# A change to a kernel

A Trainium2 kernel in raw Bass. Each change is traced through the code before it is run; then its result is given, and at the end why.

## The inputs

From the reference program:

~~~python
D_MODEL = 1024
BATCH = 1
SEQ = 256
DEPTH = 2
DEC_BATCH = 8
DEC_SEQ = 1
PAST_LEN = 2048
PAGE_SIZE = 128
N_EVEN = (DEPTH + 1) // 2
N_ODD = DEPTH // 2
MIX_WIDTH = D_MODEL
GLA_HEADS = 4
GLA_VALUE = MIX_WIDTH // 2
GLA_DV = GLA_VALUE // GLA_HEADS
GLA_DK = GLA_DV // 2
GLA_LOWRANK = 16
GATE_NORMALIZER = 16.0
GLA_CHUNK = 64
CONV_CH = MIX_WIDTH - GLA_VALUE
CONV_K = 3
IN0_WIDTHS = (GLA_HEADS * GLA_DK, GLA_HEADS * GLA_DK, GLA_VALUE, GLA_VALUE, GLA_LOWRANK,
              CONV_CH, CONV_CH, CONV_CH)
IN0_DIM = sum(IN0_WIDTHS)
S5_WIDTH = D_MODEL
S5_GROUP = 16
S5_GROUPS = S5_WIDTH // S5_GROUP
S5_STATE = 64
D_FF = 11 * 256
N_EXPERTS = 8
TOP_K = 2
D_FF_EXPERT = 7 * D_MODEL // 2
EPS = 1e-6
kernel_name = "hybrid_gla_shortconv_s5_moe_decode_step"
~~~

The reference program's inputs, by name, type and shape:

~~~text
x_prompt: float32 [1, 256, 1024]
x_sample: float32 [8, 1, 1024]
c_prompt: float32 [1, 1024]
c_sample: float32 [8, 1024]
state_gla: float32 [8, 1, 4, 64, 128]
state_conv: float32 [8, 1, 2, 512]
state_s5_re: float32 [8, 1, 64, 64]
state_s5_im: float32 [8, 1, 64, 64]
w_ada: float32 [2, 1024, 6144]
b_ada: float32 [2, 6144]
g_norm: float32 [2, 4, 1024]
w_in0: float32 [1, 1024, 3088]
w_gate_up: float32 [1, 16, 256]
b_gate_up: float32 [1, 256]
g_head_norm: float32 [1, 128]
w_conv: float32 [1, 3, 512]
w_out0: float32 [1, 1024, 1024]
w_ffn_gate: float32 [1, 1024, 2816]
w_ffn_up: float32 [1, 1024, 2816]
w_ffn_down: float32 [1, 2816, 1024]
w_in1: float32 [1, 1024, 1024]
s5_a_re: float32 [1, 64, 64]
s5_a_im: float32 [1, 64, 64]
s5_log_dt: float32 [1, 64]
s5_b_re: float32 [1, 64, 64, 16]
s5_b_im: float32 [1, 64, 64, 16]
s5_c_re: float32 [1, 64, 16, 64]
s5_c_im: float32 [1, 64, 16, 64]
s5_d: float32 [1, 64, 16]
w_glu: float32 [1, 1024, 2048]
w_router: float32 [1, 1024, 8]
w_exp_gate: float32 [1, 8, 1024, 3584]
w_exp_up: float32 [1, 8, 1024, 3584]
w_exp_down: float32 [1, 8, 3584, 1024]
~~~

## The kernel

This version passes the check below. Parts that the changes do not touch are left out, as marked.

~~~python
from contextlib import ExitStack
import numpy as np
import concourse.bass as bass
from concourse import mybir
ALU = mybir.AluOpType
ACT = mybir.ActivationFunctionType
AX = mybir.AxisListType
F32 = mybir.dt.float32
F32R = mybir.dt.float32r
I32 = mybir.dt.int32
P = 128
D = 1024
KT = D // P
TP = 256
NS = 8
T = TP + NS
NC = 1 + NS
# ... lines 18 to 21 left out
FF = 2816
FT = FF // P
EXPERTS = 8
FFE = 3584
W = 512
NCHK = FFE // W
S5T = 32
EPS = 1e-6
PIECE = KT * W
RING = 3
HALF = PIECE // 2
# ... lines 33 to 40 left out
N_IN0 = 24
IN0_COLS = [0, 512, 1024, 1552, 2064, 2576]
GLR_COL = 1536
TILES, _n = {}, 0
for _name, _count in (("ada0", 12), ("glr", 1), ("in0", N_IN0), ("ada1a", 4), ("gla", H), ("out0", KT),
# ... lines 46 to 53 stand in the diff
                 s5_d, w_glu, w_router, w_exp_gate, w_exp_up, w_exp_down,
                 y_prompt, y_sample, gla_prompt, conv_prompt, s5_re_prompt, s5_im_prompt,
                 gla_sample, conv_sample, s5_re_sample, s5_im_sample):
    with ExitStack() as ctx:
        ctx.enter_context(nc.allow_non_contiguous_dma(reason="small vectors and states"))
        def sb(name, shape, dt=F32):
            return ctx.enter_context(nc.sbuf_tensor(name, shape, dt))
        def sem(name):
            return ctx.enter_context(nc.semaphore(name))
        ring = [sb(f"ring{i}", [P, PIECE]) for i in range(RING)]
        w_hi = [sb(f"w_hi{i}", [P, HALF], F32R) for i in range(3)]
        w_lo = [sb(f"w_lo{i}", [P, HALF], F32R) for i in range(3)]
        parts = sb("parts", [P, 2 * KT * T], F32R)
        xT = sb("xT", [P, KT, T])
        hT = sb("hT", [P, KT, T])
        fT = sb("fT", [P, KT, T])
# ... lines 70 to 82 left out
        modrow = sb("modrow", [NC, W])
# ... lines 84 to 92 left out
        bank = [ctx.enter_context(nc.psum_tensor(f"bank{i}", [P, W], F32)) for i in range(8)]
        row_bank, ms_bank = bank[5], bank[6]
        def tile_bank(n):
            return bank[0 if TILES["ada1b"] <= n < TILES["glu"] else n % 4]
# ... lines 97 to 102 left out
        def view(at, *shape, rows=P):
            assert at + int(np.prod(shape)) <= ARENA
            return shaped(arena[0:rows, at:at + int(np.prod(shape))], shape)
        sq_flat = sq[:, :, :].rearrange("p a b -> p (a b)")
        fT_flat = fT[:, :, :].rearrange("p a b -> p (a b)")
# ... lines 108 to 111 left out
        xrow = view(0, 3, D)
        crow = view(3072, D, rows=NC)
# ... lines 114 to 117 left out
        v_tok = view(V * T, 2, W)
# ... lines 119 to 121 left out
        attn = view(6600, 2, W)
# ... lines 123 to 135 left out
        vs_tok = hT[0:NS, 0:2, :].rearrange("p a b -> p (a b)")[:, 0:512]
        hid = view(0, FT, T)
        silu_g = view(FT * T, 4, T)
        up_c = view((FT + 4) * T, 4, T)
# ... lines 140 to 143 left out
        c_pad = view(4928, 2, W)
        xri = [view(at, 2, T) for at in (5952, 6480, 12080)]
        c_raw = view(7920, 2, KT * 64)
        bb = view(8944, 2, W)
        b_raw = view(9968, 2, W)
        s_in = view(9968, 2, NS, S5T)
        s_out = view(9968 + W, 2, NS, S5T)
# ... lines 151 to 159 left out
        zg_sig = view(5952, 4, T)
        out_rows = view(11568, 2, P, rows=S5T)
        s_out_rows = view(11824, 4, P)
        x_tok = view(0, 3, D)
        def two(at, *shape):
            n = int(np.prod(shape))
            return [shaped(parts[:, at + n * i:at + n * i + n], shape) for i in range(2)]
        xg = two(0, KT, P)
        g_act = view(4096, 2, W)
        h_act = view(5120, 2, W)
        h_t = [two(2048 + 2 * W * i, W) for i in range(2)]
        y_job = view(7168, 2, W)
# ... lines 172 to 175 left out
        before = view(9352, P)
# ... lines 177 to 189 left out
        earlier = view(10344, EXPERTS, EXPERTS)
# ... lines 191 to 194 left out
        over_e = view(10472, EXPERTS)
        lot_base = view(10480, 16)
        lot_expert = view(10496, 16)
        over_tmp = view(10512, 16)
        over_base = view(10528, 1)
# ... lines 200 to 205 stand in the diff
            sem(n) for n in ("consts_ready", "v_step", "p_step", "a_step", "t_step"))
        start_t, start_copied, cs_ready = (sem(n) for n in ("start_t", "start_copied", "cs_ready"))
        acc_full, acc_free, row_t, mod_ready = (sem(n) for n in ("acc_full", "acc_free", "row_t", "mod_ready"))
        sq_ready, ms_ready, inv_ready, rstd_ready, h_ready, x_ready = (
            sem(n) for n in ("sq_ready", "ms_ready", "inv_ready", "rstd_ready", "h_ready", "x_ready"))
        z_full, z_copied, gate_parts, b_ready, exps_ready, kd_ready, qk_ready = (
            sem(n) for n in ("z_full", "z_copied", "gate_parts", "b_ready", "exps_ready", "kd_ready", "qk_ready"))
        tok_full, tok_copied, att_full, att_masked, ds_full, s_ready = (
            sem(n) for n in ("tok_full", "tok_copied", "att_full", "att_masked", "ds_full", "s_ready"))
        spread_ready, kv_full, kv_added, mixed_o, mixed_y, conv_u = (
            sem(n) for n in ("spread_ready", "kv_full", "kv_added", "mixed_o", "mixed_y", "conv_u"))
        osq_ready, oms_ready, oinv_ready, orstd_ready = (
            sem(n) for n in ("osq_ready", "oms_ready", "oinv_ready", "orstd_ready"))
        s5_loaded, c_raw_loaded, s5_rows_ready, exp_ready, trig_ready, s5_cols_t, s5_cols = (
            sem(n) for n in ("s5_loaded", "c_raw_loaded", "s5_rows_ready", "exp_ready", "trig_ready", "s5_cols_t",
                             "s5_cols"))
        bb_ready, pads_ready, tr_full, tr_copied = (sem(n) for n in ("bb_ready", "pads_ready", "tr_full", "tr_copied"))
        whole_turns, turn_ready, table_ready, bu_full, bu_used, w_ready, z_ready, xre_ready, xim_ready, y_full, y_used = (
            sem(n) for n in ("whole_turns", "turn_ready", "table_ready", "bu_full", "bu_used", "w_ready", "z_ready",
                             "xre_ready", "xim_ready", "y_full", "y_used"))
        last_copied, gelu_ready, s5_t, s5_out, glu_ready, s5_stored = (
            sem(n) for n in ("last_copied", "gelu_ready", "s5_t", "s5_out", "glu_ready", "s5_stored"))
        logits_full, logits_copied, lg_full, xt_full, xt_copied, moe_consts, lg_ready, sel_ready, pos_full, jobs_ready = (
            sem(n) for n in ("logits_full", "logits_copied", "lg_full", "xt_full", "xt_copied", "moe_consts",
                             "lg_ready", "sel_ready", "pos_full", "jobs_ready"))
        first_half_used, hi_ready, lo_ready = (sem(n) for n in ("first_half_used", "hi_ready", "lo_ready"))
        gath_full, xg_hi_ready, xg_lo_ready, gate_full, up_full, g_ready, h_act_ready, ht_full, ht_hi_ready, ht_lo_ready, down_done = (
            sem(n) for n in ("gath_full", "xg_hi_ready", "xg_lo_ready", "gate_full", "up_full", "g_ready", "h_act_ready",
                             "ht_full", "ht_hi_ready", "ht_lo_ready", "down_done"))
        y_ready, pick_ready, pickw_ready, spread_full, spread_copied, back_full, back_added = (
            sem(n) for n in ("y_ready", "pick_ready", "pickw_ready", "spread_full", "spread_copied",
                             "back_full", "back_added"))
        outs_t, outs_copied, y_stored = sem("outs_t"), sem("outs_copied"), sem("y_stored")
        hid_ready, out_done = sem("hid_ready"), sem("out_done")
        def columns(w, c0, n=W):
            return w[:, c0:c0 + n].rearrange("(k p) n -> p k n", p=P), KT, n
        pieces = [columns(w_ada[0], W * i) for i in range(12)]
        pieces += [columns(w_in0[0], c) for c in IN0_COLS]
        pieces += [columns(w_ada[1], W * i) for i in range(4)]
        pieces += [columns(w_out0[0], W * i) for i in range(2)]
        for i in range(0, FF, W):
            n = min(W, FF - i)
            pieces += [columns(w_ffn_gate[0], i, n), columns(w_ffn_up[0], i, n)]
        for i in range(4):
            for half in range(2):
                rows = w_ffn_down[0][half * FF // 2:(half + 1) * FF // 2, 256 * i:256 * i + 256]
                pieces.append((rows.rearrange("(k p) n -> p k n", p=P), FT // 2, 256))
        pieces += [columns(w_in1[0], W * i) for i in range(2)]
        pieces += [columns(w_ada[1], W * i) for i in range(4, 12)]
        for i in range(2):
# ... lines 256 to 264 stand in the diff
            return ring[i % RING][:, 0:k * n].rearrange("p (k n) -> p k n", n=n)
        NPIECES = len(pieces)
        DENSE_HALVES = 0
        kinds = [("gate", 0), ("up", 0)]
        for c in range(1, NCHK):
            kinds += [("gate", c), ("up", c), ("down", c - 1)]
# ... lines 271 to 281 stand in the diff
            return NH * j + DENSE_HALVES + h + 1
        def half_free(eng, j, h):
            kind, c = kinds[h // 2]
            if h % 2 == 0:
                eng.wait_ge(first_half_used, EXPERT_PIECES * j + h // 2 + 1)
# ... lines 287 to 300 stand in the diff
            with eng.Fori(0, EXPERTS) as j:
                body(j)
            eng.wait_ge(jobs_ready, 2)
            more = eng.value_load(tabi[0:1, 0:1], min_val=0, max_val=OVER)
            with eng.If(more > 0):
                with eng.Fori(0, more) as k:
                    body(k + EXPERTS)
            return more + EXPERTS
        block = ctx.enter_context(nc.Block())
        @block.sync
        def _(sp):
            for i, (src, k, n) in enumerate(pieces):
# ... lines 313 to 356 stand in the diff
                else:
                    sp.dma_start(y_sample[:, 0, :], x_tok[0:NS, b, :]).then_inc(y_stored, 16)
            sp.wait_ge(y_stored, 48)
        @block.gpsimd
        def _(pool):
# ... lines 362 to 370 left out
            pool.memset(mean_d[:, :], 1.0 / D)
# ... lines 372 to 396 left out
            pool.wait_ge(acc_free, TILES["in0"] + N_IN0)
            u = pT[:, CH_C:CH_C + 4, :]
            tmp = pT[:, CH_H:CH_H + 4, :]
            y = hT[:, 4:8, :]
# ... lines 401 to 428 left out
            for i, src in enumerate((s5_a_re, s5_a_im)):
                pool.dma_start(s5_rows[:, i, :], src[0].rearrange("(t g) p -> t (g p)", g=2)).then_inc(s5_loaded, 16)
            pool.dma_start(log_dt[:, 0:2], s5_log_dt[0].rearrange("(t g) -> t g", g=2)).then_inc(s5_loaded, 16)
            for i, src in enumerate((s5_b_re, s5_b_im)):
                pool.dma_start(b_raw[:, i, :].rearrange("q (t i) -> q t i", i=16),
                               src[0].rearrange("(t g) p i -> (g p) t i", g=2)).then_inc(s5_loaded, 16)
            for i, src in enumerate((state_s5_re, state_s5_im)):
                pool.dma_start(s_rows[:, i, :].rearrange("q (h n) -> q h n", h=2),
                               src.rearrange("(h s) n (t g) p -> (s n t) h (g p)", h=2, g=2)).then_inc(s5_loaded, 16)
# ... lines 438 to 440 left out
            for i, src in enumerate((s5_c_re, s5_c_im)):
                pool.dma_start(c_raw[:, i, :].rearrange("q (k p) -> q k p", p=64),
                               src[0].rearrange("(k g) i p -> (g i) k p", g=8)).then_inc(c_raw_loaded, 16)
            pool.wait_ge(c_raw_loaded, 32)
            pool.wait_ge(bb_ready, 1)
            pool.wait_ge(acc_full, TILES["down"] + KT)
# ... lines 447 to 459 left out
            def rotate_re(j):
# ... lines 461 to 464 left out
                pool.tensor_tensor(x[:, 0, 0:TP], x[:, 0, 0:TP], wk[:, 1, :], ALU.subtract).then_inc(xre_ready, 1)
            pads(0)
            for j in range(S5T + 1):
                if j < S5T:
# ... lines 469 to 471 left out
                    pool.tensor_tensor(wk[:, 2, :], wk[:, 2, :], wk[:, 3, :], ALU.subtract).then_inc(w_ready, 1)
# ... lines 473 to 482 left out
            pool.wait_ge(glu_ready, KT)
# ... lines 484 to 504 left out
        def _(act):
# ... lines 506 to 515 left out
            for at, src in ((0, g_norm.rearrange("l j (t p) -> (l j t) p", p=P)),
# ... lines 517 to 520 left out
                act.dma_start(rawB[at:at + src.shape[0], :], src).then_inc(vec_loaded, 16)
# ... lines 522 to 524 left out
            def evac(out, func=ACT.Copy, rows=P, n=T, **more):
                act.wait_ge(acc_full, tile[0] + 1)
                act.activation(out, tile_bank(tile[0])[0:rows, 0:n], func, **more).then_inc(acc_free, 1)
                tile[0] += 1
            def ada(i):
                if i:
                    act.wait_ge(row_t, i)
                evac(modrow[:, :], rows=NC, n=W)
            def norm(src):
                act.activation(sq[:, :, :], src[:, :, :], ACT.Square).then_inc(sq_ready, 1)
# ... lines 535 to 539 left out
            def last_states(j):
                act.wait_ge(xre_ready, j + 1)
                act.wait_ge(xim_ready, j + 1)
                act.activation(s_last[:, :, j], xri[j % 3][:, :, TP - 1], ACT.Copy)
                act.activation(s_out[:, :, :, j], xri[j % 3][:, :, TP:T], ACT.Copy).then_inc(last_copied, 1)
            act.wait_ge(start_t, 1)
            act.activation(csT[:, :, :].rearrange("p k c -> p (k c)"), bank[4][:, 0:KT * NC], ACT.Silu)\
# ... lines 547 to 551 left out
            evac(pT[0:LOWRANK, GLR, :], rows=LOWRANK)
            for t in range(N_IN0):
                if t < K_:
                    evac(pT[:, t, :], scale=0.125)
                elif OG <= t < CH_H:
                    evac(pT[:, t, :], ACT.Silu)
                else:
                    evac(pT[:, t, :])
# ... lines 560 to 574 left out
            for h in range(H):
                evac(oT[:, h, :])
            act.wait_ge(acc_free, TILES["gla"] + H)
# ... lines 578 to 580 left out
            act.wait_ge(kv_added, 2 * H)
            act.wait_ge(out_done, 16 * 12)
            for t in range(KT):
                evac(fT[:, t, :])
            act.wait_ge(acc_free, TILES["out0"] + KT)
# ... lines 586 to 597 stand in the diff
                    act.activation(R("mag"), R("dr"), ACT.Exp).then_inc(exp_ready, 1)
                    act.wait_ge(s5_rows_ready, 2)
                    act.activation(R("sin"), R("turns"), ACT.Sin, scale=TWO_PI)
                    step(act.activation(R("cos"), R("turns"), ACT.Abs))
                    act.activation(R("cos"), R("cos"), ACT.Sin, scale=-TWO_PI, bias=half_pi[0:S5T, :])\
                        .then_inc(trig_ready, 1)
            for t in range(KT):
                evac(fT[:, t, :])
            act.wait_ge(acc_free, TILES["down"] + KT)
            norm(fT)
            act.wait_ge(x_ready, 3)
            norm(xT)
            for t in range(KT):
                evac(uT[:, t, :])
            def copies(k):
                for n in range(3):
# ... lines 614 to 618 left out
                    act.activation(out, bank[7][:, 0:out.shape[1]], ACT.Copy).then_inc(tr_copied, 1)
# ... lines 620 to 657 left out
            act.activation(hT[:, :, :], hT[:, :, :], ACT.Gelu_apprx_tanh).then_inc(gelu_ready, 1)
            for i in range(2):
                act.wait_ge(s5_t, i + 1)
                if i == 0:
                    act.activation(out_rows.rearrange("q a b -> q (a b)"), bank[1][0:S5T, 0:256], ACT.Copy)\
                        .then_inc(s5_out, 1)
# ... lines 664 to 674 stand in the diff
            norm(xT)
            act.wait_ge(logits_full, 1)
            act.activation(logits_t, bank[7][0:EXPERTS, 0:T], ACT.Copy).then_inc(logits_copied, 1)
            for n in range(6):
                rows = P if n < 4 else NS
                act.wait_ge(xt_full, n + 1)
                if n >= 4:
                    act.wait_ge(moe_consts, 1)
                act.activation(x_tok[0:rows, n // 2, W * (n % 2):W * (n % 2) + W], bank[n % 4][0:rows, :], ACT.Copy)\
# ... lines 684 to 686 left out
            def xg_hi(j):
                for half in range(2):
                    act.wait_ge(gath_full, 2 * j + half + 1)
                    act.activation(xg[0][:, 4 * half:4 * half + 4, :].rearrange("q a b -> q (a b)"),
                                   bank[7 if half == 0 else 2][:, :], ACT.Copy).then_inc(xg_hi_ready, 1)
# ... lines 692 to 694 left out
            def job(j):
                def ht_hi(c):
                    act.wait_ge(ht_full, NCHK * j + c + 1)
                    act.activation(h_t[c % 2][0], bank[6][:, :], ACT.Copy).then_inc(ht_hi_ready, 1)
                for m, (kind, c) in enumerate(kinds):
                    for h in (2 * m, 2 * m + 1):
                        half_free(act, j, h)
                        split_hi(act, *half_after(j, h))
                    if kind == "gate":
                        if c >= 2:
                            act.wait_ge(h_act_ready, NCHK * j + c - 1)
                        act.activation(g_act[:, c % 2, :], bank[2 * (c % 2)][:, :], ACT.Silu).then_inc(g_ready, 1)
# ... lines 707 to 714 stand in the diff
            njobs = for_jobs(act, job)
            act.wait_ge(back_added, KT * njobs + KT)
            norm(fT)
        @block.vector
        def _(dve):
# ... lines 720 to 732 left out
            def coefs(l, part, which):
                g = [bview(vecB[:, (4 * l + 2 * part + j) * KT:(4 * l + 2 * part + j + 1) * KT], [P, KT, NC], 2)
                     for j in range(2)]
                at = 24 * part
                if which == "pre":
                    step(dve.scalar_tensor_tensor(out=coefA[2 * l + part][:, :, :], in0=modT[l][:, at + 8:at + 16, :],
                                                  scalar=1.0, in1=g[0], op0=ALU.add, op1=ALU.mult))
                else:
                    step(dve.tensor_tensor(coefG[2 * l + part][:, :, :], modT[l][:, at + 16:at + 24, :], g[1],
# ... lines 742 to 748 left out
            def pre(l, part):
# ... lines 750 to 752 left out
                for k in range(KT):
                    dve.tensor_scalar(hT[:, k, 0:TP], sq[:, k, 0:TP], A[:, k, 0:1], B[:, k, 0:1], ALU.mult, ALU.add)
                step(dve.tensor_tensor(hT[:, :, TP:T], sq[:, :, TP:T], A[:, :, 1:NC], ALU.mult))
                dve.tensor_tensor(hT[:, :, TP:T], hT[:, :, TP:T], B[:, :, 1:NC], ALU.add).then_inc(h_ready, 1)
            def post(l, part):
                inverse()
                G = coefG[2 * l + part]
                step(dve.tensor_tensor(sq[:, :, :], fT[:, :, :], bview(rstd[:, :], [P, KT, T], 1), ALU.mult))
# ... lines 761 to 783 left out
            step(dve.scalar_tensor_tensor(out=z_gate, in0=e_pos, scalar=0.0, in1=e_neg, op0=ALU.min, op1=ALU.subtract))
# ... lines 785 to 789 left out
            for a in range(2):
                b4 = b_cum[:, a, 0:TP].rearrange("p (c t) -> p c t", t=CH)
                ins = dve.tensor_tensor(e_dec[:, a, :].rearrange("p (c t) -> p c t", t=CH),
                                        b4[:, :, CH - 1:CH].broadcast_to([P, NCH, CH]), b4, ALU.subtract)
# ... lines 794 to 814 left out
            for c in range(NCH):
                src = bank[(4, 6, 7, 4)[c]]
# ... lines 817 to 819 left out
                for h in range(H):
                    rows, a = slice(64 * (h % 2), 64 * (h % 2) + 64), h // 2
                    new, add = s_chunk[rows, c, a, :], src[rows, P * h:P * h + P]
# ... lines 823 to 849 left out
            for h in range(H):
                src = bank[5][:, 128:128 + T] if h == 3 else bank[(6, 7, 4)[h]][:, 0:T]
                ins = dve.tensor_scalar(head_rstd[:, h, :], src, 1.0 / P, EPS, ALU.mult, ALU.add)
# ... lines 853 to 856 left out
            dve.scalar_tensor_tensor(out=hT[:, 0:H, :], in0=oT, scalar=vecB[:, 78:79], in1=pT[:, OG:OG + 4, :],
# ... lines 858 to 863 left out
            def prepare(part):
                V = dve
                if part == 0:
# ... lines 867 to 872 left out
                    step(V.tensor_scalar(R("tmp"), R("th"), MAGIC, MAGIC, ALU.add, ALU.subtract))
                    step(V.tensor_tensor(R("turns"), R("th"), R("tmp"), ALU.subtract))
                    step(V.tensor_scalar(R("hi"), R("turns"), 3072.0, 3072.0, ALU.add, ALU.subtract))
                    V.tensor_tensor(R("lo"), R("turns"), R("hi"), ALU.subtract).then_inc(s5_rows_ready, 1)
# ... lines 877 to 880 left out
                else:
# ... lines 882 to 888 left out
                    step(V.tensor_tensor(R("fre"), R("fre"), R("tmp"), ALU.add))
                    V.tensor_tensor(R("fim"), R("abim"), R("are"), ALU.mult)
                    step(V.tensor_tensor(R("tmp"), R("cos"), R("aim"), ALU.mult))
                    step(V.tensor_tensor(R("fim"), R("fim"), R("tmp"), ALU.subtract))
# ... lines 893 to 899 stand in the diff
                if t == 12:
                    prepare(1)
            dve.wait_ge(s5_cols_t, 1)
            dve.tensor_copy(cols.rearrange("q a b -> q (a b)"), bank[7][:, 0:256]).then_inc(s5_cols, 1)
# ... lines 904 to 911 left out
            dve.tensor_tensor(new[0], new[0], raw[1], ALU.subtract)
# ... lines 913 to 921 left out
            dve.tensor_tensor(s_in[:, 0, :, :], s_in[:, 0, :, :], s_out[:, 0, :, :], ALU.subtract)
# ... lines 923 to 929 left out
            def rest(j):
                dve.wait_ge(whole_turns, j + 1)
                t = turn[j % 2]
                step(dve.scalar_tensor_tensor(out=t, in0=steps_t, scalar=cols[:, 6, j:j + 1], in1=t,
                                              op0=ALU.mult, op1=ALU.subtract))
# ... lines 935 to 963 left out
            def s5_y(k):
                dve.wait_ge(y_full, 4 * k + 4)
                dve.scalar_tensor_tensor(out=hT[:, k, :], in0=uT[:, k, :], scalar=vecB[:, 79 + k:80 + k],
# ... lines 967 to 983 left out
            mod_rows(22)
            mod_rows(23)
            dve.wait_ge(mod_ready, 24)
            coefs(1, 0, "post")
# ... lines 988 to 994 stand in the diff
            pre(1, 1)
            dve.memset(fT[:, :, :], 0.0)
            dve.wait_ge(moe_consts, 1)
            dve.wait_ge(lg_full, 1)
# ... lines 999 to 1005 left out
            dve.tensor_tensor(ex, lg, bview(m_tok, [P, 3, EXPERTS], 2), ALU.subtract).then_inc(lg_ready, 1)
# ... lines 1007 to 1024 left out
            def picks(j):
                for b in range(3):
                    ins = dve.tensor_scalar(pick[:, b, :], slots, job_slot[:, b, bass.ds(j, 1)], None, ALU.is_equal)
# ... lines 1028 to 1036 left out
            step(dve.tensor_tensor(over_at, over_pos, over_f, ALU.subtract))
            for k in range(OVER):
# ... lines 1039 to 1048 left out
                step(dve.tensor_scalar(job_slot[:, :, EXPERTS + k], m_tok, over_base, None, ALU.subtract))
# ... lines 1050 to 1053 left out
            def xg_lo(j):
                for half in range(2):
                    dve.wait_ge(xg_hi_ready, 2 * j + half + 1)
                    hi, lo = (xg[i][:, 4 * half:4 * half + 4, :].rearrange("q a b -> q (a b)") for i in range(2))
                    dve.tensor_tensor(lo, bank[7 if half == 0 else 2][:, :], hi.bitcast(F32), ALU.subtract)\
                        .then_inc(xg_lo_ready, 1)
# ... lines 1060 to 1062 left out
            def back(j):
                for k in range(KT):
                    dve.wait_ge(back_full, KT * j + k + 1)
                    dve.tensor_tensor(fT[:, k, :], fT[:, k, :], bank[7 - k % 2][:, 0:T], ALU.add).then_inc(back_added, 1)
            def job(j):
                def ht_lo(c):
                    dve.wait_ge(ht_hi_ready, NCHK * j + c + 1)
                    dve.tensor_tensor(h_t[c % 2][1], bank[6][:, :], h_t[c % 2][0].bitcast(F32), ALU.subtract)\
                        .then_inc(ht_lo_ready, 1)
                for m, (kind, c) in enumerate(kinds):
# ... lines 1073 to 1075 left out
                    if (kind, c) == ("gate", 0):
                        back(j)
                    if kind == "gate" and c:
                        ht_lo(c - 1)
                    if kind == "up":
                        dve.wait_ge(g_ready, NCHK * j + c + 1)
                        if c >= 2:
                            dve.wait_ge(ht_full, NCHK * j + c - 1)
                        dve.tensor_tensor(h_act[:, c % 2, :], g_act[:, c % 2, :], bank[2 * (c % 2) + 1][:, :],
                                          ALU.mult).then_inc(h_act_ready, 1)
                    if (kind, c) == ("up", 1):
                        for b in range(3):
                            ins = dve.tensor_scalar(pick_w[:, b, :], slots, job_slot[:, b, bass.ds(j, 1)],
                                                    job_w[:, b, bass.ds(j, 1)], ALU.is_equal, ALU.mult)
                        ins.then_inc(pickw_ready, 1)
                    if (kind, c) == ("down", 2):
                        dve.wait_ge(spread_full, j + 1)
                        dve.tensor_copy(spread, bank[7][:, 0:T]).then_inc(spread_copied, 1)
# ... lines 1094 to 1101 stand in the diff
            for n in range(6):
                rows = P if n < 4 else NS
                dve.wait_ge(outs_t, n + 1)
                dve.tensor_copy(x_tok[0:rows, n // 2, W * (n % 2):W * (n % 2) + W], bank[n % 4][0:rows, :])\
                    .then_inc(outs_copied, 1)
        @block.tensor
        def _(pe):
# ... lines 1109 to 1118 left out
            def next_tile():
                n = tile[0]
                if TILES["ada1b"] <= n <= TILES["glu"]:
                    pe.wait_ge(acc_free, n)
                elif n >= 4:
                    pe.wait_ge(acc_free, n - 3)
                tile[0] += 1
                return tile_bank(n)
            def next_piece():
                i = piece[0]
                pe.wait_ge(ring_loaded[i % RING], 16 * (i // RING + 1))
                piece[0] += 1
                return slot(i)
            def product(out, w, c, src, kts, first, last):
                for j, k in enumerate(kts):
                    ins = mm(out, w[:, j, c:c + P], src[:, k, :], first and j == 0, last and j == len(kts) - 1)
                return ins
            def ada_part(w, out, ks):
                for k in ks:
                    ins = mm(out[0:NC, :], csT[:, k, :], w[:, k, :], k == 0, k == KT - 1)
                if k == KT - 1:
                    ins.then_inc(acc_full, 1)
            def ada(i):
                ada_part(next_piece(), next_tile(), range(KT))
            def ada_rows(i):
                l_tile = (TILES["ada0"] + i) if i < 12 else (TILES["ada1a"] + i - 12 if i < 16 else TILES["ada1b"] + i - 16)
                pe.wait_ge(acc_free, l_tile + 1)
                if i:
                    pe.wait_ge(mod_ready, i)
                for q in range(4):
                    at = 36 * (i % 2) + NC * q
                    ins = pe.transpose(row_bank[:, at:at + NC], modrow[:, P * q:P * q + P], ident[0:NC, 0:NC])
# ... lines 1151 to 1157 left out
            def dense(tiles, src, n_k=KT):
                for t in range(tiles):
                    if t % 4 == 0:
                        w = next_piece()
                    ins = product(next_tile()[:, 0:T], w, P * (t % 4), src, range(n_k), True, True)
                    ins.then_inc(acc_full, 1)
# ... lines 1164 to 1195 left out
            out = next_tile()
            for k in range(KT):
                ins = mm(out[0:LOWRANK, 0:T], glr_w[:, k, :], hT[:, k, :], k == 0, k == KT - 1)
            ins.then_inc(acc_full, 1)
            dense(N_IN0, hT)
# ... lines 1201 to 1220 left out
            for b in range(2):
                for a in range(2):
                    at = TP * b + P * a
                    ins = pe.transpose(bank[7][:, at:at + P], e_dec[:, a, P * b:P * b + P], ident[:, :])
# ... lines 1225 to 1259 left out
            for h in range(H):
                out = next_tile()
# ... lines 1262 to 1270 left out
                ins.then_inc(acc_full, 1)
# ... lines 1272 to 1274 left out
                ins = mm(out, ones[:, :], sq_flat[:, T * h:T * h + T], True, True)
            ins.then_inc(oms_ready, 1)
            pe.wait_ge(mixed_o, 1)
            pe.wait_ge(mixed_y, 1)
            dense(KT, hT)
# ... lines 1280 to 1292 stand in the diff
                                           ident[0:S5T, 0:S5T])
                    ins.then_inc(s5_cols_t, 1)
                    for i in range(2):
                        for h in range(2):
                            at = 256 * i + P * h
                            ins = pe.transpose(bank[4][:, at:at + P], s_rows[:, i, P * h:P * h + P], ident[:, :])
                    ins.then_inc(s5_cols_t, 1)
            for i in range(4):
                outs = [next_tile()[:, 0:T] for _ in range(2)]
                for half in range(2):
                    w = next_piece()
                    kts = range(half * FT // 2, (half + 1) * FT // 2)
                    if i == 0:
                        pe.wait_ge(hid_ready, kts[-1] + 1)
                    for j, out in enumerate(outs):
                        ins = product(out, w, P * j, hid, kts, half == 0, half == 1)
                        if half == 1:
                            ins.then_inc(acc_full, 1)
# ... lines 1311 to 1313 left out
            dense(KT, hT)
            def tr(k):
                pe.wait_ge(pads_ready, k + 1)
                for n in range(3):
                    if k or n:
                        pe.wait_ge(tr_copied, 3 * k + n)
                    src = bb_pad.rearrange("q a b -> q (a b)") if n == 0 else c_pad[:, n - 1, :]
                    for i in range(2 if n == 0 else 4):
                        ins = pe.transpose(bank[7][:, P * i:P * i + P], src[:, P * i:P * i + P], ident[:, :])
# ... lines 1323 to 1345 left out
            pe.wait_ge(acc_free, TILES["in1"] + KT)
            tr(0)
            bu(0)
            for j in range(S5T + 2):
# ... lines 1350 to 1355 left out
                if j < S5T:
                    if j % 4 == 0:
                        ada_w, ada_out = next_piece(), next_tile()
# ... lines 1359 to 1367 left out
            flat = s_out.rearrange("q i s t -> q i (s t)")
            for i in range(2):
                for h in range(2):
                    ins = pe.transpose(bank[2][:, 256 * i + P * h:256 * i + P * h + P], flat[:, i, P * h:P * h + P],
                                       ident[:, :])
# ... lines 1373 to 1383 stand in the diff
            for k in range(KT):
                ins = mm(bank[7][0:EXPERTS, 0:T], router_w[:, k, :], hT[:, k, :], k == 0, k == KT - 1)
            ins.then_inc(logits_full, 1)
            def token_rows(src, n, full):
                b, cols_ = n // 2, slice(P * (n // 2), min(P * (n // 2) + P, T))
                rows = cols_.stop - cols_.start
                for q in range(4):
                    ins = pe.transpose(bank[n % 4][0:rows, P * q:P * q + P], src[:, 4 * (n % 2) + q, cols_], ident[:, :])
                ins.then_inc(full, 1)
            for n in range(4):
                token_rows(hT, n, xt_full)
# ... lines 1395 to 1400 left out
            for n in range(4, 6):
                pe.wait_ge(xt_copied, n - 3)
                token_rows(hT, n, xt_full)
# ... lines 1404 to 1428 left out
            def job(j):
                def hidden(kind, c, full):
                    out = bank[2 * (c % 2) + (kind == "up")]
                    for h in range(2):
                        n = 2 * kinds.index((kind, c)) + h
                        w = [x[half_slot(n)][:, :].rearrange("p (k n) -> p k n", n=W) for x in (w_hi, w_lo)]
                        pe.wait_ge(lo_ready, half_count(j, n))
# ... lines 1436 to 1440 left out
                def turn_h(c):
                    pe.wait_ge(h_act_ready, NCHK * j + c + 1)
                    if c:
                        pe.wait_ge(ht_lo_ready, NCHK * j + c)
                    for q in range(4):
                        ins = pe.transpose(bank[6][:, P * q:P * q + P], h_act[:, c % 2, P * q:P * q + P], ident[:, :])
                    ins.then_inc(ht_full, 1)
                def down(c):
                    pe.wait_ge(ht_lo_ready, NCHK * j + c + 1)
                    for h in range(2):
                        n = 2 * kinds.index(("down", c)) + h
                        w = [x[half_slot(n)][:, :].rearrange("p (k n) -> p k n", n=D) for x in (w_hi, w_lo)]
                        pe.wait_ge(lo_ready, half_count(j, n))
                        for k in range(2):
                            q = 2 * h + k
                            for a, b in ((0, 0), (1, 0), (0, 1)):
                                for half in range(2):
                                    ins = mm(bank[4 + half][:, :], h_t[c % 2][a][:, P * q:P * q + P],
                                             w[b][:, k, W * half:W * half + W], c == q == a == b == 0,
                                             c == NCHK - 1 and q == 3 and b == 1)
                        ins.then_inc(down_done if h else first_half_used, 1)
                pe.wait_ge(xg_lo_ready, 2 * j + 2)
                hidden("gate", 0, gate_full)
                back(j)
                hidden("up", 0, up_full)
                for c in range(1, NCHK):
                    if c >= 2:
                        pe.wait_ge(h_act_ready, NCHK * j + c - 1)
                    hidden("gate", c, gate_full)
                    if c == 1:
                        pe.wait_ge(back_added, KT * j + KT)
                    turn_h(c - 1)
                    hidden("up", c, up_full)
                    down(c - 1)
                    if c == 3:
                        pe.wait_ge(pickw_ready, j + 1)
                        for b in range(3):
                            rows = P if b < 2 else NS
# ... lines 1479 to 1487 stand in the diff
            gather(0)
            njobs = for_jobs(pe, job)
            back(njobs)
            pe.wait_ge(back_added, KT * njobs + KT)
            mean_square()
            pe.wait_ge(x_ready, 5)
            for n in range(6):
                if n >= 4:
                    pe.wait_ge(outs_copied, n - 3)
                token_rows(xT, n, outs_t)
_INS = ["x_prompt", "x_sample", "c_prompt", "c_sample", "state_gla", "state_conv", "state_s5_re", "state_s5_im",
        "w_ada", "b_ada", "g_norm", "w_in0", "w_gate_up", "b_gate_up", "g_head_norm", "w_conv", "w_out0",
        "w_ffn_gate", "w_ffn_up", "w_ffn_down", "w_in1", "s5_a_re", "s5_a_im", "s5_log_dt", "s5_b_re", "s5_b_im",
        "s5_c_re", "s5_c_im", "s5_d", "w_glu", "w_router", "w_exp_gate", "w_exp_up", "w_exp_down"]
_OUTS = [((1, TP, D), "float32"), ((NS, 1, D), "float32"), ((1, 1, 4, 64, 128), "float32"),
# ... lines 1503 to 1505 left out
def kernel(**inputs):
# ... lines 1507 to 1512 left out
    for name in _INS:
        a = _np.ascontiguousarray(inputs[name])
        arrays[f"in_{name}_dram"] = a
        args.append(nc.dram_tensor(f"in_{name}_dram", a.shape, _mybir.dt.from_np(a.dtype), kind="ExternalInput").ap())
    for i, (shape, dtype) in enumerate(_OUTS):
        dt = _mybir.dt.from_np(_np.dtype(dtype))
        args.append(nc.dram_tensor(f"out_{i}_dram", shape, dt, kind="ExternalOutput").ap())
# ... lines 1520 to 1522 left out
~~~

## The check

Each version is built for the chip and then run in the instruction-level simulator with its race detector on. The run must end, and the outputs must be finite and agree with the reference within bounds. A version can fail by a data race, a semaphore race, a deadlock, NaN or inf, wrong values, a read of memory that it has not written, or a refusal by the build. The simulator fills memory that was never written with NaN and refuses most reads of bytes that still belong to an earlier tile. The race detector takes semaphore waits and drains, with what follows from them, as order. Queue order serves between TensorE's matmuls and transposes, except in the row-tile case below; on another engine it does not order a compute instruction's write after an earlier compute instruction's read, whatever the distance. It also counts as data races, when nothing orders them, two engines on one PSUM bank and 32-partition quadrant, reads included; two matmuls from different row tiles of one tiling mode into one bank and quadrant; and two Pool instructions in which different Q7 cores both read or both write the same 16 partitions, the cores being counted from each operand's start partition. A wait on an engine's compute instruction covers its earlier compute instructions. Most reads of SBUF or PSUM bytes last written under another tensor's name are refused, padding included.

## Change 1, to the kernel above

~~~diff
--- before.py
+++ after.py
@@ -46,8 +46,10 @@
                       ("ffn", 2 * FT), ("down", KT), ("in1", KT), ("ada1b", 8), ("glu", 2 * KT)):
     TILES[_name] = _n
     _n += _count
+GROUPS = [range(i, min(i + 4, FT)) for i in range(0, FT, 4)]
 ROWS = ["are", "aim", "dr", "th", "turns", "hi", "lo", "mag", "sin", "cos", "abre", "abim", "den", "fre", "fim", "tmp"]
 EXPERT_PIECES = 3 * NCHK
+HALVES = 7
 def hybrid_trunk(nc, x_prompt, x_sample, c_prompt, c_sample, state_gla, state_conv, state_s5_re, state_s5_im,
                  w_ada, b_ada, g_norm, w_in0, w_gate_up, b_gate_up, g_head_norm, w_conv, w_out0, w_ffn_gate,
                  w_ffn_up, w_ffn_down, w_in1, s5_a_re, s5_a_im, s5_log_dt, s5_b_re, s5_b_im, s5_c_re, s5_c_im,
@@ -200,6 +202,7 @@
         tabf = view(10532, 8)
         tmp24 = view(10544, 3, EXPERTS)
         ring_loaded = [sem(f"ring_loaded{i}") for i in range(RING)]
+        half_loaded = [sem(f"half_loaded{i}") for i in range(HALVES)]
         c_loaded, vec_loaded, x_loaded, small_loaded, s0_loaded = (
             sem(n) for n in ("c_loaded", "vec_loaded", "x_loaded", "small_loaded", "s0_loaded"))
         consts_ready, v_step, p_step, a_step, t_step = (
@@ -256,9 +259,9 @@
             pieces += [columns(w_glu[0], W * i), columns(w_glu[0], D + W * i)]
         used = [TILES["ada0"] + i + 1 for i in range(12)] + [TILES["in0"] + 4 * i + 4 for i in range(6)]
         used += [TILES["ada1a"] + i + 1 for i in range(4)] + [TILES["out0"] + 4 * i + 4 for i in range(2)]
-        used += [TILES["ffn"] + min(8 * (i // 2) + 8, 2 * FT) for i in range(12)]
+        used += [TILES["ffn"] + min(8 * (i // 2) + (4, 8)[i % 2], (42, 44)[i % 2]) for i in range(12)]
         used += [TILES["down"] + 2 * (i // 2) + 2 for i in range(8)] + [TILES["in1"] + 4 * i + 4 for i in range(2)]
-        used += [TILES["ada1b"] + i + 1 for i in range(8)] + [TILES["glu"] + 8 * (i // 2) + 8 for i in range(4)]
+        used += [TILES["ada1b"] + i + 1 for i in range(8)] + [TILES["glu"] + 4 * i + 4 for i in range(4)]
         assert len(used) == len(pieces)
         def slot(i):
             _, k, n = pieces[i]
@@ -271,11 +274,10 @@
         kinds.append(("down", NCHK - 1))
         released = {"gate": gate_full, "up": up_full, "down": down_done}
         NH = 2 * EXPERT_PIECES
-        def expert_slot(m):
-            n = D if kinds[m][0] == "down" else W
-            return ring[(NPIECES + m) % RING][:, :].rearrange("p (k n) -> p k n", n=n)
-        def expert_count(j, m):
-            return 16 * (EXPERT_PIECES // RING) * j + 16 * ((NPIECES + m) // RING + 1)
+        half_ring = [ring[(NPIECES + i // 2) % RING][:, HALF * (i % 2):HALF * (i % 2) + HALF] for i in range(2 * RING)]
+        half_ring.append(hT[:, :, :].rearrange("p a b -> p (a b)")[:, 0:HALF])
+        def loaded_count(j, h):
+            return 16 * (NH // HALVES) * j + 16 * (h // HALVES + 1)
         def half_slot(h):
             return (DENSE_HALVES + h) % 3
         def half_count(j, h):
@@ -287,14 +289,12 @@
             else:
                 eng.wait_ge(released[kind], NCHK * j + c + 1)
         def split_hi(act, j, h):
-            act.wait_ge(ring_loaded[(NPIECES + h // 2) % RING], expert_count(j, h // 2))
-            src = ring[(NPIECES + h // 2) % RING][:, HALF * (h % 2):HALF * (h % 2) + HALF]
-            act.activation(w_hi[half_slot(h)][:, :], src, ACT.Copy).then_inc(hi_ready, 1)
+            act.wait_ge(half_loaded[h % HALVES], loaded_count(j, h))
+            act.activation(w_hi[half_slot(h)][:, :], half_ring[h % HALVES], ACT.Copy).then_inc(hi_ready, 1)
         def split_lo(dve, j, h):
             dve.wait_ge(hi_ready, half_count(j, h))
-            src = ring[(NPIECES + h // 2) % RING][:, HALF * (h % 2):HALF * (h % 2) + HALF]
-            dve.tensor_tensor(w_lo[half_slot(h)][:, :], src, w_hi[half_slot(h)][:, :].bitcast(F32), ALU.subtract)\
-                .then_inc(lo_ready, 1)
+            dve.tensor_tensor(w_lo[half_slot(h)][:, :], half_ring[h % HALVES], w_hi[half_slot(h)][:, :].bitcast(F32),
+                              ALU.subtract).then_inc(lo_ready, 1)
         def half_after(j, h):
             return (j, h + 3) if h + 3 < NH else (j + 1, h + 3 - NH)
         def for_jobs(eng, body):
@@ -313,44 +313,51 @@
                 if i >= RING:
                     sp.wait_ge(acc_full, used[i - RING])
                 sp.dma_start(slot(i), src).then_inc(ring_loaded[i % RING], 16)
-            def load(j, m, e, first=False):
+            def load(j, h, e, first=False):
                 if not first:
-                    sp.wait_ge(lo_ready, half_count(j, 2 * (m - RING) + 1))
+                    sp.wait_ge(lo_ready, half_count(j, h - HALVES))
+                elif h < 2 * RING:
+                    sp.wait_ge(acc_full, used[NPIECES - RING + h // 2])
                 else:
-                    sp.wait_ge(acc_full, used[NPIECES - RING + m])
-                kind, c = kinds[m]
+                    sp.wait_ge(xt_full, 6)
+                kind, c = kinds[h // 2]
                 if kind == "down":
-                    rows = w_exp_down[0].rearrange("e f n -> (e f) n")[bass.ds(e * FFE + W * c, W), :]
+                    at = W * c + W // 2 * (h % 2)
+                    rows = w_exp_down[0].rearrange("e f n -> (e f) n")[bass.ds(e * FFE + at, W // 2), :]
                     src = rows.rearrange("(k p) n -> p k n", p=P)
                 else:
                     w = w_exp_gate if kind == "gate" else w_exp_up
-                    src = w[0][bass.ds(e, 1), :, W * c:W * c + W].rearrange("e (k p) n -> p (e k) n", p=P)
-                sp.dma_start(expert_slot(m), src).then_inc(ring_loaded[(NPIECES + m) % RING], 16)
+                    at = D // 2 * (h % 2)
+                    rows = w[0].rearrange("e f n -> (e f) n")[bass.ds(e * D + at, D // 2), W * c:W * c + W]
+                    src = rows.rearrange("(k p) n -> p k n", p=P)
+                to = half_ring[h % HALVES].rearrange("p (k n) -> p k n", n=D if kind == "down" else W)
+                sp.dma_start(to, src).then_inc(half_loaded[h % HALVES], 16)
             def job(j, e, after):
-                for m in range(RING, EXPERT_PIECES):
-                    load(j, m, e)
-                for m in range(RING):
-                    load(j + 1, m, after)
+                for h in range(HALVES, NH):
+                    load(j, h, e)
+                for h in range(HALVES):
+                    load(j + 1, h, after)
             def expert_of(n):
                 return sp.value_load(tabi[0:1, bass.ds(n + 1, 1)], min_val=0, max_val=EXPERTS - 1)
-            for m in range(RING):
-                load(0, m, 0, first=True)
+            for h in range(HALVES):
+                load(0, h, 0, first=True)
             with sp.Fori(0, EXPERTS - 1) as j:
                 job(j, j, j + 1)
             sp.wait_ge(jobs_ready, 2)
             more = sp.value_load(tabi[0:1, 0:1], min_val=0, max_val=OVER)
-            for m in range(RING, EXPERT_PIECES):
-                load(EXPERTS - 1, m, EXPERTS - 1)
+            for h in range(HALVES, NH):
+                load(EXPERTS - 1, h, EXPERTS - 1)
             after = expert_of(0)
-            for m in range(RING):
-                load(EXPERTS, m, after)
+            for h in range(HALVES):
+                load(EXPERTS, h, after)
             with sp.If(more > 0):
                 with sp.Fori(0, more) as k:
                     job(k + EXPERTS, expert_of(k), expert_of(k + 1))
             njobs = more + EXPERTS
-            ends = [sp.snap(expert_count(njobs, m)) for m in range(RING)]
+            end = sp.snap(loaded_count(njobs, 0))
             for b in range(3):
-                sp.wait_ge(ring_loaded[(NPIECES + b) % RING], ends[b])
+                for h in range(3 * b, min(3 * b + 3, HALVES)):
+                    sp.wait_ge(half_loaded[h], end)
                 sp.wait_ge(outs_copied, 2 * b + 2)
                 if b < 2:
                     sp.dma_start(y_prompt[0, P * b:P * b + P, :], x_tok[:, b, :]).then_inc(y_stored, 16)
@@ -586,12 +593,14 @@
             norm(fT)
             act.wait_ge(x_ready, 2)
             norm(xT)
-            for t in range(FT):
-                if t >= 4:
-                    act.wait_ge(hid_ready, t - 3)
-                evac(silu_g[:, t % 4, :], ACT.Silu)
-                evac(up_c[:, t % 4, :])
-                if t == 8:
+            for group in GROUPS:
+                for t in group:
+                    if t >= 4:
+                        act.wait_ge(hid_ready, t - 3)
+                    evac(silu_g[:, t % 4, :], ACT.Silu)
+                for t in group:
+                    evac(up_c[:, t % 4, :])
+                if 8 in group:
                     act.wait_ge(s5_loaded, 16 * 7)
                     act.activation(log_dt[:, 2:4], log_dt[:, 0:2], ACT.Exp).then_inc(exp_ready, 1)
                     act.wait_ge(s5_rows_ready, 1)
@@ -664,11 +673,13 @@
                 else:
                     act.activation(s_out_rows.rearrange("q a b -> q (a b)"), bank[2][:, :], ACT.Copy)\
                         .then_inc(s5_out, 1)
-            for t in range(KT):
-                evac(fT[:, t, :])
-                if t >= 4:
-                    act.wait_ge(glu_ready, t - 3)
-                evac(zg_sig[:, t % 4, :], ACT.Sigmoid)
+            for group in (range(0, 4), range(4, 8)):
+                for t in group:
+                    evac(fT[:, t, :])
+                for t in group:
+                    if t >= 4:
+                        act.wait_ge(glu_ready, t - 3)
+                    evac(zg_sig[:, t % 4, :], ACT.Sigmoid)
             act.wait_ge(glu_ready, KT)
             norm(fT)
             act.wait_ge(x_ready, 4)
@@ -707,8 +718,8 @@
                         if c:
                             ht_hi(c - 1)
                     if (kind, c) == ("down", NCHK - 2):
+                        ht_hi(NCHK - 1)
                         xg_hi(j + 1)
-                        ht_hi(NCHK - 1)
                 for half in range(2):
                     ins = act.activation(y_job[:, half, :], bank[4 + half][:, :], ACT.Copy)
                 ins.then_inc(y_ready, 1)
@@ -893,7 +904,8 @@
                     V.tensor_tensor(R("fre"), R("fre"), R("den"), ALU.mult)
                     V.tensor_tensor(R("fim"), R("fim"), R("den"), ALU.mult).then_inc(s5_rows_ready, 1)
             for t in range(FT):
-                dve.wait_ge(acc_free, TILES["ffn"] + 2 * t + 2)
+                group = GROUPS[t // 4]
+                dve.wait_ge(acc_free, TILES["ffn"] + group[0] + len(group) + t + 1)
                 dve.tensor_tensor(hid[:, t, :], silu_g[:, t % 4, :], up_c[:, t % 4, :], ALU.mult).then_inc(hid_ready, 1)
                 if t == 8:
                     prepare(0)
@@ -988,7 +1000,7 @@
             coefs(1, 1, "pre")
             coefs(1, 1, "post")
             for t in range(KT):
-                dve.wait_ge(acc_free, TILES["glu"] + 2 * t + 2)
+                dve.wait_ge(acc_free, TILES["glu"] + 4 * (t // 4) + 4 + t + 1)
                 dve.tensor_tensor(fT[:, t, :], fT[:, t, :], zg_sig[:, t % 4, :], ALU.mult).then_inc(glu_ready, 1)
             post(1, 0)
             dve.wait_ge(x_ready, 4)
@@ -1094,8 +1106,8 @@
                     if (kind, c) == ("down", 3):
                         picks(j + 1)
                     if (kind, c) == ("down", NCHK - 2):
+                        ht_lo(NCHK - 1)
                         xg_lo(j + 1)
-                        ht_lo(NCHK - 1)
             njobs = for_jobs(dve, job)
             back(njobs)
             post(1, 1)
@@ -1280,13 +1292,12 @@
             mean_square()
             mean_square()
             pe.wait_ge(h_ready, 2)
-            for t in range(FT):
-                if t % 4 == 0:
-                    w_gate, w_up = next_piece(), next_piece()
-                product(next_tile()[:, 0:T], w_gate, P * (t % 4), hT, range(KT), True, True).then_inc(acc_full, 1)
-                ins = product(next_tile()[:, 0:T], w_up, P * (t % 4), hT, range(KT), True, True)
-                ins.then_inc(acc_full, 1)
-                if t == 16:
+            for group in GROUPS:
+                for _ in ("gate", "up"):
+                    w = next_piece()
+                    for t in group:
+                        product(next_tile()[:, 0:T], w, P * (t % 4), hT, range(KT), True, True).then_inc(acc_full, 1)
+                if 16 in group:
                     pe.wait_ge(s5_rows_ready, 3)
                     for i, name in enumerate(("mag", "abre", "abim", "fre", "fim", "turns", "hi", "lo")):
                         ins = pe.transpose(bank[7][:, S5T * i:S5T * i + S5T], s5_rows[:, ROWS.index(name), :],
@@ -1373,11 +1384,7 @@
             ins.then_inc(s5_t, 1)
             pe.wait_ge(gelu_ready, 1)
             pe.wait_ge(s5_out, 2)
-            for t in range(KT):
-                if t % 4 == 0:
-                    w_a, w_g = next_piece(), next_piece()
-                for w in (w_a, w_g):
-                    product(next_tile()[:, 0:T], w, P * (t % 4), hT, range(KT), True, True).then_inc(acc_full, 1)
+            dense(2 * KT, hT)
             mean_square()
             mean_square()
             pe.wait_ge(h_ready, 4)
@@ -1479,9 +1486,9 @@
                             ins = pe.transpose(bank[7][:, P * b:P * b + rows], pick_w[0:rows, b, :],
                                                ident[0:rows, 0:rows])
                         ins.then_inc(spread_full, 1)
+                turn_h(NCHK - 1)
                 pe.wait_ge(spread_copied, j + 1)
                 gather(j + 1)
-                turn_h(NCHK - 1)
                 down(NCHK - 1)
             pe.wait_ge(xt_copied, 6)
             pe.wait_ge(jobs_ready, 2)
~~~

### Trace

1. Hunks in order.
 - Constants: `GROUPS` over FT=22 (five groups of 4, then 20–21) and `HALVES = 7`.
 - Semaphores: seven `half_loaded`.
 - `used`: new release counts for the ffn and glu pieces.
 - Helpers: `half_ring` has six ring halves plus the first HALF columns of `hT`; `loaded_count` is new.
 - `split_hi`/`split_lo`: they wait on and read `half_ring`.
 - SP: loads per half, prefetch of 7, new first waits, new final waits.
 - ACT ffn: gates of a group, then ups. ACT glu: four `fT`, then four `zg_sig`.
 - ACT and DVE jobs: `ht_hi(6)`/`ht_lo(6)` move before `xg_hi`/`xg_lo`.
 - DVE: new `acc_free` counts for `hid` and glu.
 - PE: ffn by group, glu through `dense`, and `turn_h(6)` before `gather(j+1)`.

2. Piece count: 12+6+4+2+12+8+2+8+4 = 58, so NPIECES%3 = 1. FFE/W = 7, EXPERT_PIECES = 21, NH = 42, and 42//7 = 6 exactly, so slot h%7 repeats across jobs. `half_ring` 0,1 lie in ring[1], 2,3 in ring[2], 4,5 in ring[0]. Pieces 55, 56, 57 occupied rings 1, 2, 0. The first loads wait for `used[55 + h//2]`, which is the right piece for each.

3. ffn `used`: i=0 gives 4, i=1 gives 8, i=9 gives 40, i=10 gives min(44,42)=42, i=11 gives min(48,44)=44. PE's tiles are gates 0–3, ups 4–7, …, last group gates 40,41 and ups 42,43. Each value is the count after the piece's last matmul. Pieces are appended gate, up per chunk, matching `for _ in ("gate", "up")`. The last chunk has n=256, and t=20,21 take columns 0 and 128, inside it.

4. ffn banks and counts. PE takes tile n after `acc_free` n-3, and ACT evacuates in the same order as PE produces. DVE waits `group[0] + len(group) + t + 1`: t=0 needs 5 (gates 0–3, up 0); t=4 needs 13 (8+4+1); t=20 needs 43; t=21 needs 44. All are exact. Could `up_c[t%4]` be overwritten before `hid[t-4]` is read? Its own evacuation has no wait, but the gate loop of the same group has already waited `hid_ready` t-3 for every t, so ACT holds that order. Closed.

5. ffn deadlock question: the S5 block now runs after t=11 on ACT, while `prepare(0)` runs after t=8 on DVE. DVE t=8 needs 8+4+9 = 21, up 8's evacuation, which precedes the block. Ups 9–11 wait on no DVE result, and gate 11 needs `hid_ready` 8, which is t=7. So ACT reaches `exp_ready` while DVE is in `prepare(0)`, and the `s5_rows_ready` exchange goes on. Gate 13 then needs hid 9, after `prepare(0)`. `prepare(1)` follows t=12, which needs count 29. PE's wait for `s5_rows_ready` 3 comes after tile 39; that tile needs `acc_free` 36, gates 16–19, and hence hid up to 15, after `prepare(1)`. The chain ends. The transposes go to banks 7 and 4, outside the rotating banks 0–3.

6. glu. Pieces alternate value, gate: w_a0, w_g0, w_a1, w_g1. `dense(2 * KT, hT)` takes one per four tiles, so tiles are a0–3, g0–3, a4–7, g4–7; ACT's order is the same. `used` is 4, 8, 12, 16: exact. DVE t=0 waits 5, t=3 waits 8, t=4 waits 13, t=7 waits 16. `zg_sig[0]` is rewritten for t=4 after `glu_ready` 1. The first tile still waits `acc_free` for the full n. `gelu_ready` and `s5_out` waits stay ahead of `dense`. Closed.

7. New load geometry. HALF = 2048. `hT` holds 8·264 = 2112 columns, so the slice fits. A gate half is 512 rows by 512 columns, viewed [P,4,512]; a down half is 256 rows by 1024, viewed [P,2,1024]. Both equal 2048 columns. Rows `e * D + at` end at 7·1024+512+512 = 8192, the limit. The k order equals the old lower and upper piece halves, so PE's `w_hi`/`w_lo` views see the same values.

8. Load counts and reuse. Load (j,h) with h≥7 waits `lo_ready` at 42j+h-6, the completion of half h-7, the same slot. For load (j+1,0): 42(j+1)-6 = 42j+36, which is half 35, and 35%7 = 0. DVE's `split_lo` waits `hi_ready`, so ACT's read is also covered. Each slot has one DMA in flight, and ACT has waited for the former value before SP issues the next, so no wait can be met by mixed increments; the Trainium skill's DMA page asks for one semaphore per in-flight slot, which this is. Slot count for (j,h): 96j+16(h//7+1); job 0's h=41 gives 96, and job 1's h=6 gives 112. Consistent.

9. Seventh slot: is `hT` still needed when half 6 lands? `pre(1, 1)` writes it, PE reads it for the router logits and in `token_rows(hT, n, xt_full)` for n=0..5. SP waits `xt_full` 6. The count is on PE's last transpose, and a wait covers PE's earlier reads; PE had waited `h_ready`, so DVE's writes are behind it too. The tail uses `xT`, `fT` and `sq`, and printed job code never names `hT`. Some view definitions are left out; `vs_tok` and `y`, which are printed, belong to layer 0. The bytes are read under the name `hT`, the name the DMA wrote.

10. Can `xt_full` 6 wait for expert weights? It needs `xt_copied` 1 and 2; ACT waits for `moe_consts` only for its own later copies. Halves 0–5 are loaded before that wait, so even ACT's first splits, three halves ahead, are not blocked.

11. Swap in the job tail. PE: `turn_h(6)` waits `h_act_ready` 7j+7 (DVE's up 6) and `ht_lo_ready` 7j+6 (DVE's gate 6), both earlier than the ("down", 5) slot on DVE. ACT's `ht_hi(6)` then gets `ht_full`, DVE's `ht_lo(6)` gets `ht_hi_ready`; after it come gather, `xg_hi`, `xg_lo`, in the same order on three engines. No cycle. Bank 6: `down(6)` waits `ht_lo_ready` 7j+7 before the next job's `back` writes banks 6 and 7. Bank 7: `gather` still follows `spread_copied`. Bank 2's old gate 5 was read before `h_act_ready` 7j+6. `h_t[0]` rewritten for c=6 was last read by `down(4)`; ACT has already waited `down_done` 7j+6 in the ("down", 5) turn through `half_free`. The body of `gather` is left out, but its position relative to `spread_copied` is kept.

12. End on SP: `end` = 96·njobs+16, exactly the last prefetch of each slot. b=0,1,2 cover slots 0–2, 3–5 and 6. ACT's extra splits cover only halves 0–2, which were loaded, and nobody rewrites the rest. Named semaphores total about 120, below the 256 on the core, of which some are reserved.

13. No fault found. The riskiest new access is the DMA into `hT` as the seventh slot; `sp.wait_ge(xt_full, 6)` closes its first use and `lo_ready` at h-7 every later one. The remaining doubt is left-out uses of `hT` and the body of `gather`. The forecast is a pass.

Verdict before the run: it passes the check (chance of passing: 88 in 100).

### Result

The version failed with a data race.

~~~text
PsumBankConflict: PSUM bank conflict (core 0): PE WRITE(bank7) and the earlier DVE READ(bank7) both use PSUM bank 7, partitions 0-31, and nothing orders them: the earlier instruction is DVE instruction #1409 and engine PE is only synchronized with DVE instructions through #1408.
Prior Instruction I-5081 : DVE TensorTensor wait:S[xg_hi_ready]>=R[DVE_tmp_5078] out=[dt.float32r@parts_set+1024:[[4224, 128], [1, 512]]] in=[dt.float32@bank7_set:[[512, 128], [1, 512]], dt.float32@parts_set:[[4224, 128], [1, 512]]] op=AluOpType.subtract  update:S[xg_lo_ready]++1
Current Instruction I-8968 :  PE Matmult wait:S[spread_copied]>=R[PE_tmp_8963] out=[dt.float32@bank7_set:[[512, 128], [1, 264]]] in=[dt.float32@arena_set+8960:[[12608, 128], [1, 264]], dt.float32@arena_set+7168:[[12608, 128], [1, 128]]] start_tensor_calc=True stop_tensor_calc=True tile_size=(128, 128) tile_position=(0, 0)  update:S[back_full]++1
~~~

## Trying a fix

The DVE read #1409 is the subtract of `xg_lo` for half 0: its output is `parts` at 1024, its bank is 7. The PE write updates `back_full` and waits `spread_copied`, so it is the first matmul of a `back`. Inside `job`, PE waits `xg_lo_ready` 2j+2 before `back(j)`; the closing `back(njobs)` has no such wait. Before the change `xg_lo(j + 1)` preceded `ht_lo(NCHK - 1)`, so the `ht_lo_ready` wait in `down(6)` covered both. The DVE swap makes `ht_lo(6)` #1408 and leaves #1409 behind it. A repair has to order the last `xg_lo` before `back(njobs)`. The last job ends with `xg_lo(njobs)`, hence count 2*njobs+2. A wait there keeps the swap; restoring the DVE order would undo it.

~~~diff
--- before.py
+++ after.py
@@ -1495,4 +1495,5 @@
             gather(0)
             njobs = for_jobs(pe, job)
+            pe.wait_ge(xg_lo_ready, 2 * njobs + 2)
             back(njobs)
             pe.wait_ge(back_added, KT * njobs + KT)
~~~

The wait follows both halves of the last `xg_lo`, and through `xg_hi_ready` also the ACT reads of banks 7 and 2, so `back(njobs)` and the later `token_rows` write behind them. The count is reached: two from job 0's preparation and two per job. DVE's `xg_lo(njobs)` precedes its own `back(njobs)` and needs only `gather(njobs)`, already issued, so no cycle forms. The remaining risk is a second fault in left-out lines or around `hT`; it looks small. Chance of passing: 90 in 100.

The patched version passed the check.

The run confirms that the missing order lay before `back(njobs)`: with the wait there the check passes, though the patched version was not run on a chip. The patch cures the fault and keeps the new order on ACT, DVE and PE. Bank 7 alone needs only half 0 of the last `xg_lo`, a count of 2*njobs+1; the count 2*njobs+2, the form that opens each job, also waits for half 1, which reads bank 2. The try says that `xg_lo(njobs)` needs only `gather(njobs)`. It also waits for ACT's `xg_hi(njobs)`, which waits for that gather's `gath_full`, so there is still no cycle. The bodies of PE's `gather` and `back`, and the call of `xg_lo(0)`, are left out of the print; that the racing write belongs to `back` rests on its update of `back_full` in the message.

## Why change 1 failed

The deciding rule is the check's own: a wait on an engine's compute instruction covers that engine's earlier compute instructions and none of its later ones. Of the DVE semaphores, `down(NCHK - 1)` waits for `ht_lo_ready` and `lo_ready`, not for `xg_lo_ready`. So before the change the last `xg_lo`'s read of bank 7 was protected by its place ahead of `ht_lo(NCHK - 1)` in DVE's order, not by a wait of its own.

On a chip, the Trainium skill's PSUM page says a TensorE write against a VectorE read in one bank and quadrant raises `PSUM_COLLISION`, status 1004. The `xg_lo` values at stake have no later job to use them, so the risk is the error. Whether the two overlap in time, with `down(NCHK - 1)` between them, is not run.

The trace in hindsight. Step 11 went wrong. It says "`down(6)` waits `ht_lo_ready` 7j+7 before the next job's `back` writes banks 6 and 7". That wait covers bank 6's reader, `ht_lo(6)`, but after the swap no longer bank 7's reader, `xg_lo(j+1)`. The step checked bank 7 only against `spread_copied` for `gather`, and assumed that a next job always follows.

Two printed places showed otherwise: the swapped DVE pair, and the tail `njobs = for_jobs(pe, job)` followed directly by `back(njobs)`, without the `xg_lo_ready` wait that opens each job.

Bank 2's `xg_lo` read was already safe: PE's later `token_rows(xT, n, outs_t)` follows its wait for `back_added`, which comes after `xg_lo` on DVE. The load counts, `used` values and `hT` slot in steps 2 to 10 stand. Step 13's "No fault found" falls with step 11.

To carry over. When two instructions on one engine are swapped, list every wait that covered the one now later only because it preceded the other, and follow each into the code after the loop as well as the next iteration.
